# A change to a kernel

A Trainium2 kernel in raw Bass. Each change is traced through the code before it is run; then its result is given, and at the end why.

## The inputs

From the reference program:

~~~python
D_MODEL = 1024
BATCH = 1
SEQ = 512
DEPTH = 1
DEC_BATCH = 8
DEC_SEQ = 1
PAST_LEN = 2048
PAGE_SIZE = 128
H_A = 4
DK_A = 128
DV_A = 128
W_QK_A = H_A * DK_A
W_V_A = H_A * DV_A
C_CONV = 2 * W_QK_A + W_V_A
CONV_W = 4
CHUNK = 64
H_B = 8
HD_B = 64
W_B = H_B * HD_B
MOBA_BLOCK = 256
MOBA_TOPK = 3
Q_BLOCK = 64
ROPE_THETA = 500000.0
ROT_DIM = HD_B // 4
D_FF = 4 * D_MODEL
EPS = 1e-6
SPLIT_SIZES = (C_CONV, W_V_A, H_A, H_A, W_B, W_B, W_B, D_MODEL, D_MODEL)
N_IN = C_CONV + W_V_A + 2 * H_A + 3 * W_B + 2 * D_MODEL
F32 = jnp.float32
kernel_name = 'hybrid_gated_delta_moba_step'
_drawn_inputs = setup_inputs
def setup_inputs(seed: int = 0) -> dict:
    key = jax.random.key(seed)
    keys = jax.random.split(key, 20)
    n_pages = PAST_LEN // PAGE_SIZE
    n_pool = (DEC_BATCH * n_pages * 5) // 4
    def normal(k, shape, scale):
        return jax.random.normal(k, shape, F32) * scale
    def gain(k, shape):
        return 1.0 + normal(k, shape, 0.02)
    perm = jax.random.permutation(keys[4], n_pool)
    page_table = perm[:DEC_BATCH * n_pages].reshape(DEC_BATCH, n_pages).astype(jnp.int32)
    dt = jnp.exp(jax.random.uniform(keys[9], (DEPTH, H_A), F32, math.log(1e-3), math.log(1e-1)))
    return {
        'x_prompt': normal(keys[0], (BATCH, SEQ, D_MODEL), 1.0),
        'x_sample': normal(keys[1], (DEC_BATCH, DEC_SEQ, D_MODEL), 1.0),
        'cache_k': normal(keys[2], (DEPTH, n_pool, PAGE_SIZE, H_B, HD_B), 1.0),
        'cache_v': normal(keys[3], (DEPTH, n_pool, PAGE_SIZE, H_B, HD_B), 1.0),
        'page_table': page_table,
        'state_delta': normal(keys[5], (DEPTH, DEC_BATCH, H_A, DK_A, DV_A), 0.05),
        'state_conv': normal(keys[6], (DEPTH, DEC_BATCH, CONV_W - 1, C_CONV), 1.0),
        'norm1_w': gain(keys[7], (DEPTH, D_MODEL)),
        'w_in': normal(keys[8], (DEPTH, D_MODEL, N_IN), D_MODEL ** -0.5),
        'conv_w': normal(keys[10], (DEPTH, CONV_W, C_CONV), CONV_W ** -0.5),
        'a_log': jnp.log(jax.random.uniform(keys[11], (DEPTH, H_A), F32, 1.0, 16.0)),
        'dt_bias': dt + jnp.log(-jnp.expm1(-dt)),
        'delta_norm_w': gain(keys[12], (DEPTH, DV_A)),
        'w_proj_a': normal(keys[13], (DEPTH, W_V_A, D_MODEL), W_V_A ** -0.5),
        'w_proj_b': normal(keys[14], (DEPTH, W_B, D_MODEL), W_B ** -0.5),
        'w_out': normal(keys[15], (DEPTH, D_MODEL, D_MODEL), D_MODEL ** -0.5),
        'norm2_w': gain(keys[16], (DEPTH, D_MODEL)),
        'w_up': normal(keys[17], (DEPTH, D_MODEL, D_FF), D_MODEL ** -0.5),
        'w_down': normal(keys[18], (DEPTH, D_FF, D_MODEL), D_FF ** -0.5),
        'norm_f_w': gain(keys[19], (D_MODEL,)),
    }
def setup_inputs(seed=0):
    import zlib
    import numpy as np
    out = dict(_drawn_inputs(seed))
    spreads = {}
    factors = {'delta_norm_w': 65.478,
     'norm2_w': 9.353,
     'norm_f_w': 23.397,
     'cache_k': 4.447,
     'cache_v': 4.073}
    for name, (base, spread) in spreads.items():
        noise = np.random.default_rng([zlib.crc32(name.encode()), seed]).standard_normal(out[name].shape)
        drawn = base * np.exp(spread * noise) if base else spread * noise
        out[name] = jnp.asarray(drawn.astype(out[name].dtype))
    for name, factor in factors.items():
        out[name] = (out[name] * factor).astype(out[name].dtype)
    return out
~~~

## The kernel

This version passes the check below. Parts that the changes do not touch are left out, as marked.

~~~python
from contextlib import ExitStack
import numpy as np
import concourse.bass as bass
from concourse import mybir
ALU = mybir.AluOpType
ACT = mybir.ActivationFunctionType
AX = mybir.AxisListType
F32 = mybir.dt.float32
F32R = mybir.dt.float32r
I32 = mybir.dt.int32
U8 = mybir.dt.uint8
P = 128
DM = 1024
SEQ = 512
NS = 8
NT = SEQ + NS
# ... lines 17 to 19 left out
NPAGE = PAST // PAGE
# ... lines 21 to 23 left out
HB, DB = 8, 64
WB = HB * DB
# ... lines 26 to 36 left out
ATT_SCALE = DB ** -0.5
# ... lines 38 to 42 left out
N1 = len(UNITS1)
# ... lines 44 to 49 left out
K_ID, K_ONE, K_TRI, K_CAUS, K_STRICT, K_INCT, K_LT8, K_ROPE = 0, 128, 256, 384, 512, 640, 768, 832
K_N = K_ROPE + 5 * ROT
# ... lines 52 to 59 left out
def delta_order():
# ... lines 61 to 63 left out
    for i in range(n + LAG):
        if i < n:
            order.append(slots[0][i])
        if i >= LAG:
# ... lines 68 to 75 stand in the diff
    c = np.zeros((P, K_N), np.float32)
    c[:, K_ID:K_ID + P] = np.eye(P)
    c[:, K_ONE:K_ONE + P] = 1.0
    c[:, K_TRI:K_TRI + P] = i[:, None] <= i[None, :]
# ... lines 80 to 86 left out
    pos[:4] = np.arange(SEQ).reshape(4, P)
# ... lines 88 to 96 left out
class Link:
    def __init__(self, eng, sem):
        self.eng, self.sem, self.n = eng, sem, 0
    def __call__(self, ins):
        self.n = self.n + 1
        ins.then_inc(self.sem, 1)
        self.eng.wait_ge(self.sem, self.n)
def hybrid_step(nc, const_f, const_m, x_prompt, x_sample, cache_k, cache_v, page_table, state_delta, state_conv,
                norm1_w, w_in, conv_w, a_log, dt_bias, delta_norm_w, w_proj_a, w_proj_b, w_out, norm2_w,
# ... lines 106 to 111 stand in the diff
    with ExitStack() as ctx:
        pos = [16512]
        def at(name, shape, dt=F32, offset=None):
            size = int(np.prod(shape[1:])) * (1 if dt == U8 else 4)
            if offset is None:
                offset = pos[0]
                pos[0] += (size + 31) // 32 * 32
            return nc.alloc_sbuf_tensor_at(name, shape, dt, offset=offset)
        w_raw = at("w_raw", [P, 4, KT, P])
        v_high = at("v_high", [P, 2, 2 * WB], F32R, pos[0] - 16384)
        v_low = at("v_low", [P, 2, 2 * WB], F32R, pos[0] - 8192)
# ... lines 123 to 127 left out
        vb1 = at("vb1", [P, WB], F32, split_at + 12800)
        xh = at("xh", [P, KT, NT], F32R)
        xl = at("xl", [P, KT, NT], F32R)
        ht_at = pos[0]
# ... lines 132 to 134 left out
        cf = at("cf", [P, K_N])
        cm = at("cm", [P, 2, LEVELS, P], U8)
        fw = at("fw", [P, R_N])
# ... lines 138 to 175 left out
        qb = at("qb", [P, NS, WB], F32, r2)
# ... lines 177 to 183 left out
        mtqk = at("mtqk", [P, 4, 2 * WB], F32, r2 + 16640)
        junk = at("junk", [P, DM], F32, r2 + 16640)
        xn = at("xn", [P, 2, NT], F32, r2 + 16640 + 4096)
        r1 = pos[0]
        ring = at("ring", [P, 4, 2, WB], F32, r1)
        lg = at("lg", [P, NS, HB, NPAGE], F32, r1 + 16384)
        mtv = at("mtv", [P, 4, WB], F32, r1 + 20480)
        cmf = at("cmf", [P, 2, LEVELS, P], F32, r1 + 20480)
        vnew = at("vnew", [P, HA, DA], F32, r1 + 20480)
        st = at("st", [P, 2, HA, DA], F32, r1 + 22528)
        vb0 = at("vb0", [P, WB], F32, r1 + 26624)
        tm = at("tm", [P, NCH, CC], F32, r1 + 28672)
        xin = at("xin", [P, 5, DM], F32, r1 + 28672)
        wr = at("wr", [R_N, P], F32, r1 + 28672 + 20480)
        state = at("state", [P, NS * HA, DA], F32, r1 + 36864)
# ... lines 199 to 206 stand in the diff
        kt = at("kt", [P, 4, SEQ], F32, r1 + 69760)
        prob = at("prob", [P, 2, 512], F32, r1 + 77952)
        d0 = r1 + 61568
# ... lines 210 to 218 left out
        gate_b = at("gate_b", [P, 8, NT], F32, r1)
        mh = at("mh", [P, KT, NT], F32R, r1)
        ml = at("ml", [P, KT, NT], F32R, r1 + 16640)
        sga = at("sga", [P, NT], F32, r1 + 53248)
        sgb = at("sgb", [P, NT], F32, r1 + 55328)
        mx_ = at("mx_", [P, NT], F32, r1 + 57408)
        sqh = at("sqh", [P, 2, NT], F32, r1 + 33280)
        ssum = at("ssum", [P, NT], F32, r1 + 37440)
        rel = at("rel", [P, 2, NT], F32, r1 + 39520)
        uu = at("uu", [P, 2, NT], F32, r1 + 43680)
        wf = at("wf", [P, DM], F32, r1 + 61568)
        yy = at("yy", [P, 2, DM], F32, r1 + 65664)
        assert r1 + 82208 <= 229376, r1 + 82208
        ps = ctx.enter_context(nc.psum_tensor("ps", [P, 8 * 512], F32))
        def bank(b, n=512, rows=P):
            return ps[0:rows, b * 512:b * 512 + n]
        def unit_ps(b):
            return ps[:, b * 1024 + 256:b * 1024 + 256 + NT]
        ident, ones = cf[:, K_ID:K_ID + P], cf[:, K_ONE:K_ONE + P]
        def sem(name):
            return ctx.enter_context(nc.semaphore(name))
# ... lines 240 to 256 stand in the diff
            lv_e0 lv_e1 lv_e_out0 lv_e_out1 lv_d0 lv_d1 lv_d_out0 lv_d_out1 wt_sums wt_out vn_sums vn_new o_sums s_sums s_out osq_out on_ms on_root
            on_ready on_turned on_gated ona_h_out ona_l_out sm_t1 sm_outer sm_outer_out gate_out mix_ready
            mh_out ml_out h_out sq2_out ssum_ready hx_h hx_l rel_out relsq_out uu_ready uh_out ul_out yt_turned
# ... lines 260 to 266 stand in the diff
                sm_t1o sm_osq sm_oroot sm_oh os_h""".split(),
            "tensor": """fw_turned rb_sums scr_turned ba_turned tail_turned sel2_turned bias_sums den_sums gc_sums sm_sums
                sm_bsums sm_kv sm_o sm_osum ss_sums""".split(),
        }
        once_sem = {engine: sem(f"{engine}_steps") for engine in once}
        once_at = {name: (engine, i) for engine, steps in once.items() for i, name in enumerate(steps)}
        once_done = dict.fromkeys(once, 0)
        def did(name):
            engine, i = once_at[name]
            assert once_done[engine] == i, name
            once_done[engine] += 1
            return once_sem[engine], 1
        def done(name):
            engine, i = once_at[name]
            return once_sem[engine], i + 1
# ... lines 282 to 302 left out
        def split_high(act, u, base=0):
# ... lines 304 to 307 left out
            act.activation(w_high[:, u % 2], w_raw[:, s], ACT.Copy).then_inc(S_hi, 1)
# ... lines 309 to 333 left out
        def _(sp):
            sp.dma_start(cf[:], const_f).then_inc(id_landed, 16)
# ... lines 336 to 340 left out
            sp.dma_start(wr[R_CW:R_CW + 48, :], conv_w[0].rearrange("i (t p) -> (i t) p", p=P)).then_inc(c_landed, 16)
            sp.dma_start(wr[R_DN:R_DN + 1, :], delta_norm_w).then_inc(c_landed, 16)
            sp.dma_start(cmf[:], const_m.rearrange("p (a l c) -> p a l c", a=2, l=LEVELS)).then_inc(c_landed, 16)
            sp.dma_start(alog[:], bc(a_log, [P, HA])).then_inc(c_landed, 16)
            sp.dma_start(dtb[:], bc(dt_bias, [P, HA])).then_inc(c_landed, 16)
            sp.dma_start(scr[:], state_conv[0].rearrange("b i c -> (b i) c")).then_inc(c_landed, 16)
            sp.dma_start(pt[:], page_table.rearrange("b n -> (b n)").rearrange("(o n) -> o n", o=1)).then_inc(pt_landed, 16)
# ... lines 348 to 359 stand in the diff
                        sp.dma_start(ring[:, r % 4, i, :],
                                     cache[bass.ds(page, 1), :, :].rearrange("o l c -> l (o c)"))\
                            .then_inc(kv_landed[r % 4], 16)
# ... lines 363 to 365 left out
            for r in range(8):
                if r < 4:
                    sp.wait_ge(S["k_red"], GROUPS - 3 + r)
# ... lines 369 to 376 left out
            for u in range(U_GATE + 12, U_MLP):
                load_unit(sp, u)
                if u == U_GATE + 12:
                    sp.wait_ge(S["s_out"], NCH)
                    sp.dma_start(sd_prompt[0, 0].rearrange("h d e -> d h e"), st[:, NCH % 2]).then_inc(stored, 16)
                if u == U_MERGE + 4:
                    sp.wait_ge(S["sm_outer_out"], 8)
                    sp.dma_start(sd_sample[0].rearrange("b h d e -> d (b h) e"), state[:]).then_inc(stored, 16)
                if u >= U_OUT:
                    j = u - U_OUT
                    sp.wait_ge(S["mix_ready"], j + 1)
                    sp.dma_start(ht[:, j], ht_dram[:, j]).then_inc(ht_landed, 16)
# ... lines 389 to 399 left out
            sp.dma_start(wf[:], bc(norm_f_w.rearrange("(o n) -> o n", o=1), [P, DM])).then_inc(wf_landed, 16)
            for t in range(5):
                sp.wait_ge(S["y_out"], t + 1)
                if t < 4:
                    sp.dma_start(y_prompt[0, t * P:(t + 1) * P, :], yy[:, t % 2]).then_inc(stored, 16)
                else:
                    sp.dma_start(y_sample.rearrange("b s d -> (b s) d"), yy[0:NS, 0]).then_inc(stored, 16)
                if t < 3:
                    sp.wait_ge(stored, 16 * (4 + t))
            sp.wait_ge(stored, 16 * 8)
            sp.wait_ge(stored_kv, 16 * 4)
# ... lines 411 to 417 stand in the diff
                    g.tensor_tensor(ring[:, r % 4], ring[:, r % 4], bc(qb[:, b:b + 1, :], [P, 2, WB]), ALU.mult)\
                        .then_inc(S["k_prod"], 1)
            def by_head(ap):
                return ap.rearrange("p (h d) -> p h d", h=HA)
            def wide(ap):
                return bc(ap.rearrange("p (h o) -> p h o", o=1), [P, HA, DA])
# ... lines 424 to 432 left out
            for stage, c in delta_order():
                values(VALUES.get(stage.rstrip("0123456789"), 0))
                if stage == "turn":
                    q, k, vv = (by_head(tm[:, c, i * 512:(i + 1) * 512]) for i in range(3))
                    if c == 0:
                        g.wait_ge(*done("gate_ready"))
                        g.wait_ge(S["tm_out"], 12)
# ... lines 440 to 450 left out
        def _(act):
            A = act.activation
            link = Link(act, a_own)
            for t in range(5):
                n = P if t < 4 else NS
                act.wait_ge(x_landed[t], 16)
                if t == 0:
                    act.wait_ge(S["ms_ready"], 1)
                A(junk[0:n, :], xin[0:n, t, :], ACT.Square, accum_out=ss[0:n, t:t + 1]).then_inc(S["x_squares"], 1)
                act.wait_ge(S["x_squares"], t + 1)
                if t < 4:
                    load_unit(act, t)
            act.wait_ge(S["ms_ready"], 2)
            A(rstd[:], ss[:], ACT.Sqrt).then_inc(*did("root_ready"))
            act.wait_ge(*done("rb_sums"))
            A(rb[:], unit_ps(3), ACT.Copy).then_inc(*did("rb_out"))
            for k in range(KT):
                act.wait_ge(S["xn_ready"], k + 1)
                A(xh[:, k], xn[:, k % 2], ACT.Copy).then_inc(S["xh_out"], 1)
# ... lines 470 to 472 left out
            act.wait_ge(S["ht_out"], KT)
            act.dma_start(ht_dram, ht[:]).then_inc(ht_kept, 16)
            def turned_out(m):
                act.wait_ge(S["mq_turned"], m + 1)
                if m == 8:
                    act.wait_ge(*done("masks_out"))
                src = bank(4 + m % 2).rearrange("p (t c) -> p t c", t=4)
                dst = mtqk[:, :, m * P:(m + 1) * P] if m < 8 else mtv[:, :, (m - 8) * P:(m - 7) * P]
                A(dst, src, ACT.Copy).then_inc(S["mt_out"], 1)
            def conv_turned_out(j):
                act.wait_ge(S["tm_turned"], j + 1)
                A(tm[:, :, j * P:(j + 1) * P], bank(4 + j % 2).rearrange("p (t c) -> p t c", t=4), ACT.Copy)\
                    .then_inc(S["tm_out"], 1)
            def silu(j):
                act.wait_ge(S["conv_out"], j + 1)
                A(cvr[:, j % 2], cvr[:, j % 2], ACT.Silu).then_inc(S["silu_out"], 1)
            m_of = {u: (j if kind == "q" else 4 + j if kind == "k" else 8 + j)
                    for u, (kind, j, _) in enumerate(UNITS1) if kind in "qkv"}
            for u, (kind, j, _) in enumerate(UNITS1):
# ... lines 492 to 495 left out
                if kind in "qkv":
                    m = m_of[u]
                    if m >= 2:
                        act.wait_ge(S["mq_turned"], m - 1)
                    A(mq[:, m % 2], unit_ps(u % 2), ACT.Copy).then_inc(unit_out, 1)
                    if kind == "v":
                        act.wait_ge(unit_out, u + 1)
                        A(vnew_s[:, j], mq[:, m % 2, SEQ:NT], ACT.Copy).then_inc(S["vn_out"], 1)
                        act.wait_ge(S["vn_out"], j + 1)
                elif kind == "ba":
# ... lines 506 to 516 stand in the diff
                    if j >= 2:
                        conv_turned_out(j - 2)
                else:
                    A(zs[:, j], unit_ps(u % 2), ACT.Silu).then_inc(unit_out, 1)
                    if j == 0:
                        silu(11)
# ... lines 523 to 532 stand in the diff
                    act.wait_ge(S["rope_k"], 2)
                    act.dma_start(k_prompt[0, 0].rearrange("(t p) h d -> p t (h d)", p=P), mtqk[:, :, WB:])\
                        .then_inc(stored_kv, 16)
                    act.dma_start(k_sample[0].rearrange("b s h d -> (b s) (h d)"), mts[:, WB:2 * WB])\
                        .then_inc(stored_kv, 16)
                if u == 14:
                    A(beta[:], ba[:, :, 0:HA], ACT.Sigmoid).then_inc(*did("sig_out"))
                    link(A(alog[:], alog[:], ACT.Exp))
                    act.wait_ge(*done("sp_in"))
                    link(A(gt[:], gt[:], ACT.Exp, scale=-1.0))
                    A(gt[:], gt[:], ACT.Ln, bias=1.0).then_inc(*did("sp_out"))
                if u == 15:
                    act.wait_ge(S["mt_out"], 12)
                    act.wait_ge(S["mts_out"], 12)
                    act.dma_start(v_prompt[0, 0].rearrange("(t p) h d -> p t (h d)", p=P), mtv[:])\
# ... lines 548 to 553 stand in the diff
                    load_unit(act, u + 4)
                act.wait_ge(unit_done, u + 1)
                if n not in (6, 7):
                    split_high(act, u + 2)
# ... lines 558 to 574 stand in the diff
                    act.wait_ge(S["att_pv"], n - 1)
                M = (n // HB + 1) * P
                A(probt[:, n % 2, 0:M], bank(2 + n % 2, M), ACT.Copy).then_inc(S["pt_out"], 1)
            def attention_high(c):
                act.wait_ge(S["att_pv"], HB * (c + 1))
                A(onb_h[:, :, c * P:(c + 1) * P], bank(4).rearrange("p (t c) -> p t c", t=4),
                  ACT.Copy).then_inc(S["onb_h_out"], 1)
            for n in range(NA):
                q_t, h = divmod(n, HB)
                N = (q_t + 1) * P
                act.wait_ge(S["att_max"], n + 1)
                if n >= 2:
                    act.wait_ge(S["pt_turned"], n - 1)
                A(prob[:, n % 2, 0:N], score_bank(n, N), ACT.Exp, bias=nbias[:, n % 3:n % 3 + 1],
                  accum_out=rs[:, n:n + 1]).then_inc(S["att_exp"], 1)
# ... lines 590 to 601 left out
            act.wait_ge(S["k_prod"], GROUPS)
            A(cst[:], ps[0:3 + NS, 5 * 512:5 * 512 + CC], ACT.Copy).then_inc(*did("tail_out"))
            act.wait_ge(*done("tail_out"))
            act.dma_start(sc_prompt[0, 0], cst[0:3, :]).then_inc(stored_cs, 16)
            act.dma_start(sc_sample[0, :, 2, :], cst[3:3 + NS, :]).then_inc(stored_cs, 16)
# ... lines 607 to 609 left out
            A(lg[:], lg[:], ACT.Exp, scale=ATT_SCALE).then_inc(*did("lg_exp"))
            A(own[:], own[:], ACT.Exp, scale=ATT_SCALE).then_inc(*did("own_exp"))
# ... lines 612 to 620 left out
            A(wz[:, 0:2048].rearrange("p (b g a h) -> p b g a h", b=NS, g=NPAGE, a=2)[:, :, :, 0],
              lg[:].rearrange("p b h g -> p b g h"), ACT.Copy).then_inc(*did("wz_high"))
            A(wz[:, 2048:], cf[:, K_ONE:K_ONE + P], ACT.Copy).then_inc(*did("wz_end"))
# ... lines 624 to 640 left out
            for stage, c in delta_order():
# ... lines 642 to 656 left out
                elif stage == "turn":
                    act.wait_ge(S["q_turned"], c + 1)
                    A(Dm[:, p], by_head(bank(4 + 2 * p)), ACT.Copy).then_inc(S["qt_out"], 1)
                    act.wait_ge(S["ktr_turned"], c + 1)
                    A(Em[:, p], by_head(bank(5 + 2 * p)), ACT.Copy).then_inc(S["kt_out"], 1)
                    act.wait_ge(S["qg_turned"], c + 1)
                    A(qgt[:, p], by_head(bank(p)), ACT.Copy).then_inc(S["qgt_out"], 1)
                elif stage == "start":
                    act.wait_ge(S["e_turned"], c + 1)
                    A(Em[:, p], by_head(bank(4 + 2 * p)), ACT.Copy).then_inc(S["e_out"], 1)
# ... lines 667 to 708 left out
            A(knt[:], bank(5, DA, 32), ACT.Copy).then_inc(*did("sm_t1o"))
# ... lines 710 to 717 left out
            A(ona_h[:, :, SEQ:NT], s3[:, 0:32].rearrange("p (h b) -> p h b", h=HA), ACT.Copy).then_inc(*did("sm_oh"))
            act.wait_ge(*done("os_ready"))
            A(onb_h[:, :, SEQ:NT], s4[:, 0:32].rearrange("p (c b) -> p c b", c=4), ACT.Copy).then_inc(*did("os_h"))
            gate(15)
            for j in range(8):
                split_high(act, U_MERGE + j + 2)
                act.wait_ge(S["mix_ready"], j + 1)
                A(mh[:, j], mx_[:], ACT.Copy).then_inc(S["mh_out"], 1)
            for j in range(8):
# ... lines 727 to 731 left out
                A(xh[:, j], ht[:, j], ACT.Copy, scale=fw[:, R_N2 + j:R_N2 + j + 1]).then_inc(S["hx_h"], 1)
            def mlp(g, last=False):
                for i in range(16):
                    if 1 <= i <= 8:
                        act.wait_ge(S["uu_ready"], g * 8 + i)
                        A(mh[:, i - 1], uu[:, (i - 1) % 2], ACT.Copy).then_inc(S["uh_out"], 1)
                    if not (last and i >= 14):
                        split_high(act, U_MLP + i + 2, g * 16)
                    if i < 8:
                        act.wait_ge(unit_done, g * 16 + (U_MLP + i + 1))
                        A(rel[:, i % 2], unit_ps((U_MLP + i) % 2), ACT.Relu).then_inc(S["rel_out"], 1)
# ... lines 743 to 755 left out
        def _(v):
            link = Link(v, v_own)
            TT, TS, STT = v.tensor_tensor, v.tensor_scalar, v.scalar_tensor_tensor
            link(v.memset(ba[:], 0.0))
            v.memset(ss[:], 1.0).then_inc(S["ms_ready"], 1)
            for k in range(KT):
                v.wait_ge(S["xt_turned"], k + 1)
                v.tensor_copy(ht[:, k], unit_ps(k % 3)).then_inc(S["ht_out"], 1)
            v.wait_ge(S["ms_ready"], 1)
            v.wait_ge(S["x_squares"], 5)
            TS(ss[:], ss[:], 1.0 / DM, EPS, ALU.mult, ALU.add).then_inc(S["ms_ready"], 1)
            v.wait_ge(*done("root_ready"))
            v.reciprocal(rstd[:], rstd[:]).then_inc(*did("rstd_ready"))
            v.wait_ge(*done("fw_turned"))
            v.tensor_copy(fw[:], ps[:, 1024:1024 + R_N]).then_inc(*did("fw_out"))
            v.wait_ge(*done("fw_out"))
            v.wait_ge(*done("rb_out"))
            for k in range(KT + 1):
                if k < KT:
                    v.wait_ge(S["ht_out"], k + 1)
                    if k >= 2:
                        v.wait_ge(S["xl_out"], k - 1)
                        v.wait_ge(S["xh_out"], k - 1)
                    STT(xn[:, k % 2], ht[:, k], fw[:, R_N1 + k:R_N1 + k + 1], rb[:], ALU.mult, ALU.mult)\
                        .then_inc(S["xn_ready"], 1)
                if k > 0:
                    v.wait_ge(S["xh_out"], k)
                    TT(xl[:, k - 1], xn[:, (k - 1) % 2], xh[:, k - 1].bitcast(F32), ALU.subtract)\
                        .then_inc(S["xl_out"], 1)
# ... lines 785 to 787 left out
            for i in range(3):
                ins = v.tensor_copy(xp4[:, :, :, i],
                                    bank(6, 12 * 24).rearrange("p (t b i) -> p t b i", t=12, i=3)[:, :, :, i])
                if i == 2:
                    ins.then_inc(*did("scr_out"))
                else:
# ... lines 794 to 801 stand in the diff
                    v.wait_ge(S["k_prod"], i + 1)
                    v.tensor_reduce(lg[:, b, :, 2 * r:2 * r + 2].rearrange("p h g -> p g h"),
                                    ring[:, i % 4].rearrange("p g (h d) -> p g h d", d=DB), AX.X, ALU.add)\
                        .then_inc(S["k_red"], 1)
            rope = cf[:, K_ROPE:].rearrange("p (t c) -> p t c", t=5)
            def rotate(x, cos, sin, tmp):
# ... lines 808 to 814 left out
                return TT(x2, ts[2], ts[3], ALU.add)
            def sample_rotate(first):
                x = mts[:, first:first + WB].rearrange("b (h d) -> b h d", d=DB)
                cs = [bc(rope[0:NS, 4:5, o:o + HALF], [NS, HB, HALF]) for o in (0, HALF)]
# ... lines 819 to 834 stand in the diff
                if kind == "c":
                    conv(j)
                if u > 0 and UNITS1[u - 1][0] in "qkv":
                    m = (u - 1) - (1 if u - 1 > 4 else 0)
                    v.wait_ge(S["mq_turned"], m + 1)
                    v.tensor_copy(mts[:, m * P:(m + 1) * P], bank(6, P, NS)).then_inc(S["mts_out"], 1)
                if u == 4:
                    v.wait_ge(S["mts_out"], 4)
                    sample_rotate(0).then_inc(*did("rope_q"))
                if u == 5:
                    v.wait_ge(*done("ba_turned"))
                    link(v.tensor_copy(ba[:, 0:4, :], bank(7, 32).rearrange("p (t c) -> p t c", t=4)))
                    v.tensor_copy(ba[0:NS, 4, :], bank(7, 40, NS)[:, 32:40]).then_inc(*did("ba_out"))
                if u == 10:
                    v.wait_ge(S["mts_out"], 8)
# ... lines 850 to 855 stand in the diff
                        tmps = [t.rearrange("p t (h d) -> p t h d", d=HALF) for t in tmp]
                        xx = x[:, :, 8 * half:8 * half + 8, :]
                        c4 = [bc(rope[:, 0:4, o:o + HALF].rearrange("p t (o d) -> p t o d", o=1), [P, 4, HB, HALF])
                              for o in (0, HALF)]
                        quarter = [tmps[0][:, :, 0:8], tmps[0][:, :, 8:16], tmps[1][:, :, 0:8], tmps[1][:, :, 8:16]]
                        ins = rotate(xx, c4[0], c4[1], quarter)
                        if half:
                            ins.then_inc(S["rope_k"], 1)
                        else:
                            link(ins)
                    v.wait_ge(S["rope_k"], 2)
                    t = cvr[0:NS, 0]
                    link(TT(t, mts[:, 0:WB], mts[:, WB:2 * WB], ALU.mult))
                    v.tensor_reduce(own[:], t.rearrange("b (h d) -> b h d", d=DB), AX.X, ALU.add)\
                        .then_inc(*did("own_out"))
                    v.wait_ge(*done("own_out"))
                if u == 13:
                    link(TT(gg[:], ba[:, :, HA:], bc(dtb[:].rearrange("p (o h) -> p o h", o=1), [P, 5, HA]), ALU.add))
                    link(TS(gt[:], gg[:], -1.0, None, ALU.mult))
                    TT(gt[:], gg[:], gt[:], ALU.max).then_inc(*did("sp_in"))
                if u == 15:
                    v.wait_ge(*done("sp_out"))
                    link(TS(gg[:], gg[:], 0.0, None, ALU.max))
                    link(TT(gg[:], gg[:], gt[:], ALU.add))
                    link(TT(gg[:], gg[:], bc(alog[:].rearrange("p (o h) -> p o h", o=1), [P, 5, HA]), ALU.mult))
# ... lines 881 to 889 stand in the diff
                   onb_h[:, :, c * P:(c + 1) * P].bitcast(F32), ALU.subtract).then_inc(S["onb_l_out"], 1)
            def sums_inverse(n):
                v.wait_ge(S["att_exp"], n + 1)
                link(v.reciprocal(rrs[:, n % 2:n % 2 + 1], rs[:, n:n + 1]))
# ... lines 894 to 900 stand in the diff
                N = (q_t + 1) * P
                if n >= 2:
                    sums_inverse(n - 2)
                v.wait_ge(S["att_sums"], n + 1)
                link(TT(score_bank(n)[:, N - P:N], score_bank(n)[:, N - P:N], cf[:, K_CAUS:K_CAUS + P], ALU.add))
                if n >= 3:
                    v.wait_ge(S["att_exp"], n - 2)
                v.tensor_reduce(nbias[:, n % 3:n % 3 + 1], score_bank(n, N), AX.X, ALU.max, negate=True)\
                    .then_inc(S["att_max"], 1)
                if n_red < GROUPS:
                    reduce_keys(n_red, 1)
                    n_red += 1
# ... lines 913 to 924 left out
            for half in range(2):
# ... lines 926 to 928 left out
                ins = v.tensor_reduce(s1[:, 8 + 4 * half:12 + 4 * half], src, AX.X, ALU.add)
                if half:
                    ins.then_inc(*did("sel_red"))
# ... lines 932 to 935 left out
            v.wait_ge(S["k_prod"], GROUPS)
# ... lines 937 to 963 left out
            TT(bd8[:], bc(pmt[:, 0:1, :], [NS, NS, P]), bc(eye.rearrange("r (b o) -> r b o", o=1), [NS, NS, P]),
               ALU.mult).then_inc(*did("bias_ready"))
            v.wait_ge(*done("bias_sums"))
            TT(lg[:].rearrange("p b h g -> p (b h g)"), lg[:].rearrange("p b h g -> p (b h g)"), ps[:, 4 * 512:6 * 512],
               ALU.add).then_inc(*did("lg_biased"))
# ... lines 969 to 971 left out
            TT(s2[0:NS, :].rearrange("r (b h) -> r b h", b=NS), bc(own[:].rearrange("r (o h) -> r o h", o=1), [NS, NS, HB]),
               bc(eye.rearrange("r (b o) -> r b o", o=1), [NS, NS, HB]), ALU.mult).then_inc(*did("row_sums"))
# ... lines 974 to 980 left out
            for c in range(NCH):
                v.wait_ge(S["sq_out"], c + 1)
                v.tensor_reduce(qks[:, c], sq4[:, c], AX.X, ALU.add).then_inc(S["sq_red"], 1)
            v.wait_ge(S["sq_red"], NCH)
            TS(qks[:], qks[:], EPS, None, ALU.add).then_inc(*did("ssr_in"))
# ... lines 986 to 1031 left out
            for stage, c in delta_order():
# ... lines 1033 to 1054 left out
                elif stage == "products":
# ... lines 1056 to 1058 left out
                    for h in range(HA):
                        ins = STT(An[:, p, h], head4(bank(4 + 2 * p))[:, h], nbeta[:, c, h:h + 1], An[:, p, h],
# ... lines 1061 to 1079 left out
                elif stage == "new_state":
# ... lines 1081 to 1083 left out
                    else:
# ... lines 1085 to 1087 left out
                        for h in range(HA):
                            ins = STT(st[:, (c + 1) % 2, h], st[:, c % 2, h], glx[:, c, h:h + 1],
# ... lines 1090 to 1099 left out
                elif stage == "keep_out":
                    v.wait_ge(S["on_turned"], c + 1)
                    for h in range(HA):
                        ins = STT(An[:, p, h], head4(bank(4 + 2 * p))[:, h], fw[:, R_DN:R_DN + 1],
# ... lines 1104 to 1188 left out
            for j in range(8):
# ... lines 1190 to 1197 left out
                TT(mx_[:], sga[:], sgb[:], ALU.add).then_inc(S["mix_ready"], 1)
# ... lines 1199 to 1203 left out
            for j in range(8):
                v.wait_ge(unit_done, U_OUT + j + 1)
                v.wait_ge(ht_landed, 16 * (j + 1))
                TT(ht[:, j], unit_ps((U_OUT + j) % 2), ht[:, j], ALU.add).then_inc(S["h_out"], 1)
                split_low(v, U_OUT + j + 2)
                v.wait_ge(S["sq2_out"], j + 1)
                if j == 0:
                    v.wait_ge(stored, 48)
                    v.tensor_copy(ssum[:], sqh[:, 0]).then_inc(S["ssum_ready"], 1)
                else:
                    v.wait_ge(S["ssum_ready"], j)
                    TT(ssum[:], ssum[:], sqh[:, j % 2], ALU.add).then_inc(S["ssum_ready"], 1)
# ... lines 1216 to 1222 left out
            def mlp(g, last=False):
                for i in range(16):
# ... lines 1225 to 1228 left out
                    if i >= 8:
                        j = i - 8
                        v.wait_ge(unit_done, g * 16 + (U_MLP + i + 1))
                        TT(ht[:, j], unit_ps((U_MLP + i) % 2), ht[:, j], ALU.add).then_inc(S["h_out"], 1)
# ... lines 1233 to 1241 left out
            v.wait_ge(wf_landed, 16)
            for t in range(5):
                n = P if t < 4 else NS
                v.wait_ge(S["y_sq"], t + 1)
                TS(ss[0:n, t:t + 1], ss[0:n, t:t + 1], 1.0 / DM, EPS, ALU.mult, ALU.add).then_inc(S["y_ms"], 1)
                v.wait_ge(S["y_root"], t + 1)
                link(v.reciprocal(rstd[0:n, t:t + 1], rstd[0:n, t:t + 1]))
                if t >= 2:
                    v.wait_ge(stored, 16 * (2 + t))
# ... lines 1251 to 1253 left out
        def _(pe):
            mm, tr = pe.matmul, pe.transpose
            def turn4(dst_bank, srcs, n=P):
                for i, s in enumerate(srcs):
                    last = tr(bank(dst_bank)[:, i * P:(i + 1) * P], s, ident)
                return last
            pe.wait_ge(id_landed, 16)
            for t in range(5):
                pe.wait_ge(x_landed[t], 16)
            for k in range(KT):
                if k >= 3:
                    pe.wait_ge(S["ht_out"], k - 2)
# ... lines 1266 to 1268 left out
                last.then_inc(S["xt_turned"], 1)
            pe.wait_ge(S["ht_out"], KT)
            pe.wait_ge(c_landed, 16 * 8)
            tr(ps[:, 1024:1024 + R_N], wr[:], cf[0:R_N, K_ID:K_ID + R_N]).then_inc(*did("fw_turned"))
            pe.wait_ge(*done("rstd_ready"))
            for t in range(5):
                n = P if t < 4 else NS
                last = mm(unit_ps(3)[:, t * P:t * P + n], bc(rstd[0:n, t:t + 1], [n, P]),
                          cf[0:n, K_ID:K_ID + n], start=True, stop=True, skip_group_check=True)
            last.then_inc(*did("rb_sums"))
            pe.wait_ge(*done("rb_out"))
            for t in range(12):
                last = tr(bank(6)[:, t * 24:(t + 1) * 24], scr[:, t * P:(t + 1) * P], cf[0:24, K_ID:K_ID + 24])
            last.then_inc(*did("scr_turned"))
            def turn_moba(m):
                u = m if m < 4 else m + 1
                pe.wait_ge(unit_out, u + 1)
                if m >= 2:
                    pe.wait_ge(S["mt_out"], m - 1)
                if m >= 1:
# ... lines 1289 to 1296 stand in the diff
                pe.wait_ge(S["silu_out"], j + 1)
                if j >= 2:
                    pe.wait_ge(S["tm_out"], j - 1)
# ... lines 1300 to 1309 stand in the diff
                        .then_inc(unit_done, 1)
                else:
                    product(pe, u, unit_ps(u % 2), xh, xl).then_inc(unit_done, 1)
                if u == 5:
                    pe.wait_ge(unit_out, 5)
                    for t in range(5):
# ... lines 1316 to 1339 stand in the diff
                    pe.wait_ge(S_lo, u + 1)
                    if 0 < n < GATES_EARLY:
                        pe.wait_ge(S["gate_out"], n)
                    elif n >= GATES_EARLY + 2:
                        pe.wait_ge(S["gate_out"], n - 1)
                end = product(pe, u, gate_ps(n), xh[:, first:last], xl[:, first:last], range(first, last),
# ... lines 1346 to 1365 stand in the diff
            def turn_probs(n):
                pe.wait_ge(S["diag_out"], n + 1)
                pe.wait_ge(S["att_exp"], n + 1)
                if n >= 2:
                    pe.wait_ge(S["pt_out"], n - 1)
                for t in range(n // HB + 1):
                    last = mm(bank(2 + n % 2)[:, t * P:(t + 1) * P], prob[:, n % 2, t * P:(t + 1) * P], dg[:, n % 2],
                              start=True, stop=True, skip_group_check=True)
                last.then_inc(S["pt_turned"], 1)
            def pv_prompt(n):
# ... lines 1376 to 1379 left out
                if n == 0:
                    pe.wait_ge(S["tm_out"], 12)
# ... lines 1382 to 1409 left out
            pe.wait_ge(S["k_red"], GROUPS)
# ... lines 1411 to 1415 left out
            pe.wait_ge(*done("sel_red"))
# ... lines 1417 to 1419 left out
            pe.wait_ge(*done("bias_ready"))
# ... lines 1421 to 1430 left out
            pe.wait_ge(*done("gate_ready"))
# ... lines 1432 to 1444 left out
            def values(n):
                for g in range(values_done[0], min(values_done[0] + n, GROUPS)):
# ... lines 1447 to 1453 left out
                    for i in range(2):
                        first = (b * NPAGE + 2 * r + i) * 2 * HB
# ... lines 1456 to 1655 left out
~~~

## The check

Each version is built for the chip and then run in the instruction-level simulator with its race detector on. The run must end, and the outputs must be finite and agree with the reference within bounds. A version can fail by a data race, a semaphore race, a deadlock, NaN or inf, wrong values, a read of memory that it has not written, or a refusal by the build. The simulator fills memory that was never written with NaN and refuses most reads of bytes that still belong to an earlier tile. The race detector takes semaphore waits and drains, with what follows from them, as order. Queue order serves between TensorE's matmuls and transposes, except in the row-tile case below; on another engine it does not order a compute instruction's write after an earlier compute instruction's read, whatever the distance. It also counts as data races, when nothing orders them, two engines on one PSUM bank and 32-partition quadrant, reads included; two matmuls from different row tiles of one tiling mode into one bank and quadrant; and two Pool instructions in which different Q7 cores both read or both write the same 16 partitions, the cores being counted from each operand's start partition. A wait on an engine's compute instruction covers its earlier compute instructions. Most reads of SBUF or PSUM bytes last written under another tensor's name are refused, padding included.

## Change 1, to the kernel above

~~~diff
--- before.py
+++ after.py
@@ -68,8 +68,9 @@
             order.append(slots[1][i - LAG])
     return order
 GROUPS = NS * NPAGE // 2
-RED_STEP0 = 6
-RED_T1 = 2 * (N1 - RED_STEP0)
+U_C, U_Z, U_TURN = 13, 25, 17
+def keys_in_unit(u):
+    return 0 if u < 8 else 2 if u < U_C or u >= U_Z else 1 + u % 2
 R_N1, R_N2, R_CW, R_DN, R_N = 0, 8, 16, 64, 65
 def constants():
     i = np.arange(P)
@@ -106,6 +107,7 @@
                 w_up, w_down, norm_f_w, y_prompt, y_sample, k_prompt, v_prompt, sd_prompt, sc_prompt,
                 k_sample, v_sample, sd_sample, sc_sample):
     ht_dram = nc.dram_tensor("ht_dram", [P, KT, NT], F32, kind="Internal").ap()
+    qb_dram = nc.dram_tensor("qb_dram", [NS, WB], F32, kind="Internal").ap()
     xp, xs = x_prompt[0], x_sample.rearrange("b s d -> (b s) d")
     ck = cache_k[0].rearrange("n l h d -> n l (h d)")
     cv = cache_v[0].rearrange("n l h d -> n l (h d)")
@@ -199,8 +201,7 @@
         zs = at("zs", [P, 4, NT], F32, r1 + 53248)
         mts = at("mts", [NS, 3 * WB], F32, r1 + 61568)
         mq = at("mq", [P, 2, NT], F32, r1 + 67712)
-        pre = at("pre", [P, 2, 3 + SEQ], F32, r1 + 71872)
-        cvr = at("cvr", [P, 2, SEQ], F32, r1 + 76000)
+        cvr = at("cvr", [P, 2, SEQ], F32, ht_at + 2 * NT * 4)
         scr = at("scr", [3 * NS, CC], F32, r1 + 71872)
         baf = at("baf", [8, NT], F32, r1 + 80128)
         qt = at("qt", [P, 4, SEQ], F32, r1 + 61568)
@@ -240,17 +241,17 @@
         def bc(ap, shape):
             return ap.broadcast_to(shape)
         (c_landed, x_landed0, x_landed1, x_landed2, x_landed3, x_landed4, pt_landed, st_landed, stored, stored_kv,
-         stored_cs, wf_landed, ht_kept, ht_landed, id_landed) = [sem(n) for n in (
+         stored_cs, wf_landed, ht_kept, ht_landed, id_landed, qb_kept, qb_landed) = [sem(n) for n in (
             "c_landed", "x_landed0", "x_landed1", "x_landed2", "x_landed3", "x_landed4", "pt_landed", "st_landed",
-            "stored", "stored_kv", "stored_cs", "wf_landed", "ht_kept", "ht_landed", "id_landed")]
+            "stored", "stored_kv", "stored_cs", "wf_landed", "ht_kept", "ht_landed", "id_landed", "qb_kept", "qb_landed")]
         x_landed = [x_landed0, x_landed1, x_landed2, x_landed3, x_landed4]
         w_landed = [sem(f"w_landed{i}") for i in range(4)]
         kv_landed = [sem(f"kv_landed{i}") for i in range(4)]
         a_own, v_own, g_own = sem("a_own"), sem("v_own"), sem("g_own")
         w_split_hi, w_split_lo, unit_done = sem("w_split_hi"), sem("w_split_lo"), sem("unit_done")
         unit_out = sem("unit_out")
-        names = """x_squares ms_ready xt_turned ht_out xn_ready xh_out xl_out mq_turned mt_out mts_out vn_out qb_sums qb_out rope_k
-            k_prod k_red conv_out silu_out tm_turned tm_out qk_turned qk_out att_sums att_max att_exp pt_turned
+        names = """x_squares ms_ready xt_turned ht_out xn_ready xh_out xl_out mq_turned mt_out mts_out vn_out rope_k
+            k_prod k_red tap_out conv_out silu_out tm_turned tm_out qk_turned qk_out att_sums att_max att_exp pt_turned
             pt_out att_pv onb_h_out onb_l_out sel_turned pv_done sq_out sq_red gu_ready gb_sums
             dec_in dec_n dec_t gl_in gl_out q_scaled qg_scaled k_scaled k_ready q_turned qt_out qg_turned
             qgt_out ktr_turned kt_out kk_sums an_ready qk_sums qkt_ready d_ready e_turned e_out lv_q0 lv_q1 lv_q_out0 lv_q_out1
@@ -260,7 +261,7 @@
             y_sq y_ms y_root y_out v_scaled vb_masked vb_turned vb_out diag_out v_high_out v_low_pool v_low_dve""".split()
         S = {n: sem(n) for n in names}
         once = {
-            "vector": """rstd_ready fw_out scr_out masks_out pre_zero rope_q ba_out own_out sp_in gate_ready sel_red bias_ready
+            "vector": """rstd_ready fw_out scr_out masks_out rope_q ba_out own_out sp_in gate_ready sel_red bias_ready
                 lg_biased row_sums den_out gc_out ssr_in wz_low row_head sm_conv sm_ms sm_bd sm_decay sm_dlt sm_bdo
                 sm_oms sm_on os_ready os_l inv_ready""".split(),
             "scalar": """root_ready rb_out sig_out sp_out tail_out lg_exp own_exp egc_out ssr_out wz_high wz_end sm_silu sm_root sm_bdin
@@ -348,12 +349,20 @@
             sp.dma_start(sc_sample[0, :, 0:2, :], state_conv[0, :, 1:3, :]).then_inc(stored, 16)
             sp.wait_ge(pt_landed, 16)
             npool = cache_k.shape[1]
+            def keep_queries():
+                sp.wait_ge(*done("rope_q"))
+                sp.dma_start(qb_dram, mts[:, 0:WB]).then_inc(qb_kept, 16)
+                sp.wait_ge(qb_kept, 16)
+                sp.dma_start(qb[:].rearrange("p b c -> p (b c)"),
+                             bc(qb_dram.rearrange("(o b) c -> o (b c)", o=1), [P, NS * WB])).then_inc(qb_landed, 16)
             def stream(cache, first, base, b=None):
                 for r in range(8):
                     if b is not None:
                         taken, count = low_done(r + 4)
                         sp.wait_ge(taken, b * 4 + (count - 4))
                     elif r >= 4 or not first:
+                        if first and r == 4:
+                            keep_queries()
                         sp.wait_ge(S["k_red"], base + (r - 3))
                     for i in range(2):
                         page = sp.value_load(pt[0:1, bass.ds(base * 2 + (2 * r + i), 1)], min_val=0, max_val=npool - 1)
@@ -411,7 +420,7 @@
             sp.wait_ge(stored_cs, 16 * 2)
         @block.gpsimd
         def _(g):
-            g.wait_ge(S["qb_out"], NS)
+            g.wait_ge(qb_landed, 16)
             for b in range(NS):
                 for r in range(8):
                     g.wait_ge(kv_landed[r % 4], b * 64 + 32 * (r // 4 + 1))
@@ -506,11 +515,12 @@
                     A(baf[:], unit_ps(u % 2)[0:8, :], ACT.Copy).then_inc(unit_out, 1)
                 elif kind == "c":
                     if j == 0:
-                        act.wait_ge(*done("scr_out"))
-                        act.wait_ge(*done("pre_zero"))
+                        act.wait_ge(ht_kept, 16)
+                        act.wait_ge(*done("own_out"))
                     if j >= 2:
-                        act.wait_ge(S["conv_out"], j - 1)
-                    link(A(pre[:, j % 2, 3:3 + SEQ], unit_ps(u % 2)[:, 0:SEQ], ACT.Copy))
+                        act.wait_ge(S["tm_turned"], j - 1)
+                    A(cvr[:, j % 2], unit_ps(u % 2)[:, 0:SEQ], ACT.Copy,
+                      scale=fw[:, R_CW + 36 + j:R_CW + 37 + j]).then_inc(S["tap_out"], 1)
                     A(tail[:, j], unit_ps(u % 2)[:, SEQ - 3:NT], ACT.Copy).then_inc(unit_out, 1)
                     if j >= 1:
                         silu(j - 1)
@@ -523,10 +533,6 @@
                         conv_turned_out(10)
                     if j == 1:
                         conv_turned_out(11)
-                if u in (5, 6):
-                    for b in range(4 * (u - 5), 4 * (u - 5) + 4):
-                        act.wait_ge(S["qb_sums"], b + 1)
-                        A(qb[:, b], bank(4 + b % 4), ACT.Copy).then_inc(S["qb_out"], 1)
                 if u - 1 in m_of:
                     turned_out(m_of[u - 1])
                 if u == 11:
@@ -548,6 +554,16 @@
                         .then_inc(stored_kv, 16)
                     act.dma_start(v_sample[0].rearrange("b s h d -> (b s) (h d)"), mts[:, 2 * WB:])\
                         .then_inc(stored_kv, 16)
+                if U_TURN <= u < U_TURN + 8:
+                    if u == U_TURN:
+                        act.wait_ge(stored_kv, 64)
+                        act.wait_ge(*done("own_out"))
+                        act.wait_ge(qb_kept, 16)
+                        act.wait_ge(*done("ba_out"))
+                    n = u - U_TURN
+                    act.wait_ge(S["qk_turned"], n + 1)
+                    A((qt if n < 4 else kt)[:, n % 4], bank(6 + n % 2), ACT.Copy, scale=ATT_SCALE if n < 4 else 1.0)\
+                        .then_inc(S["qk_out"], 1)
             def gate(n):
                 u = U_GATE + n
                 if n < 4:
@@ -558,17 +574,7 @@
                 if n == 0:
                     act.wait_ge(ht_kept, 16)
                 A((gate_a if n < 8 else gate_b)[:, n % 8], gate_ps(n), ACT.Sigmoid).then_inc(S["gate_out"], 1)
-            act.wait_ge(stored_kv, 64)
-            act.wait_ge(*done("own_out"))
-            for n in range(8):
-                act.wait_ge(S["qk_turned"], n + 1)
-                if n == 0:
-                    act.wait_ge(S["conv_out"], 12)
-                    act.wait_ge(*done("ba_out"))
-                A((qt if n < 4 else kt)[:, n % 4], bank(n % 4), ACT.Copy, scale=ATT_SCALE if n < 4 else 1.0)\
-                    .then_inc(S["qk_out"], 1)
-                if n == 3:
-                    gate(0)
+            gate(0)
             def turned_probs(n):
                 act.wait_ge(S["pt_turned"], n + 1)
                 if n >= 2:
@@ -794,8 +800,6 @@
                     link(ins)
             v.wait_ge(c_landed, 16 * 8)
             v.tensor_copy(cm[:], cmf[:]).then_inc(*did("masks_out"))
-            v.wait_ge(*done("scr_out"))
-            v.memset(pre[:, :, 0:3], 0.0).then_inc(*did("pre_zero"))
             def reduce_keys(n0, n):
                 for i in range(n0, n0 + n):
                     b, r = divmod(i, 8)
@@ -819,16 +823,17 @@
                 tmp = [s[0:NS, :].rearrange("b (h d) -> b h d", d=HALF) for s in (s1, s2, s3, s4)]
                 return rotate(x, cs[0], cs[1], tmp)
             def conv(j):
-                u = 13 + j
+                u = U_C + j
+                v.wait_ge(S["tap_out"], j + 1)
                 v.wait_ge(unit_out, u + 1)
-                if j >= 2:
-                    v.wait_ge(S["tm_turned"], j - 1)
-                c, x = cvr[:, j % 2], pre[:, j % 2]
+                c, x = cvr[:, j % 2], unit_ps(u % 2)
                 w = [fw[:, R_CW + 12 * i + j:R_CW + 12 * i + j + 1] for i in range(CW)]
-                link(TS(c, x[:, 0:SEQ], w[0], None, ALU.mult))
-                link(STT(c, x[:, 1:1 + SEQ], w[1], c, ALU.mult, ALU.add))
-                link(STT(c, x[:, 2:2 + SEQ], w[2], c, ALU.mult, ALU.add))
-                STT(c, x[:, 3:3 + SEQ], w[3], c, ALU.mult, ALU.add).then_inc(S["conv_out"], 1)
+                for back in (1, 2, 3):
+                    ins = STT(c[:, back:SEQ], x[:, 0:SEQ - back], w[3 - back], c[:, back:SEQ], ALU.mult, ALU.add)
+                    if back < 3:
+                        link(ins)
+                    else:
+                        ins.then_inc(S["conv_out"], 1)
             n_red = 0
             for u, (kind, j, _) in enumerate(UNITS1):
                 split_low(v, u + 2)
@@ -850,6 +855,7 @@
                     v.wait_ge(*done("rope_q"))
                     sample_rotate(WB).then_inc(S["rope_k"], 1)
                     v.wait_ge(S["mt_out"], 8)
+                    v.wait_ge(ht_kept, 16)
                     x = mtqk[:].rearrange("p t (h d) -> p t h d", d=DB)
                     tmp = [cvr[:, 0].rearrange("p (t c) -> p t c", t=4), cvr[:, 1].rearrange("p (t c) -> p t c", t=4)]
                     for half in range(2):
@@ -881,9 +887,8 @@
                     link(TS(gg[:], gg[:], -1.0, None, ALU.mult))
                     v.wait_ge(*done("sig_out"))
                     TS(nbeta[:], beta[:], -1.0, None, ALU.mult).then_inc(*did("gate_ready"))
-                if u >= RED_STEP0:
-                    reduce_keys(n_red, 2)
-                    n_red += 2
+                reduce_keys(n_red, keys_in_unit(u))
+                n_red += keys_in_unit(u)
             def attention_low(c):
                 v.wait_ge(S["onb_h_out"], c + 1)
                 TT(onb_l[:, :, c * P:(c + 1) * P], bank(4).rearrange("p (t c) -> p t c", t=4),
@@ -894,7 +899,6 @@
                 if n >= 2:
                     v.wait_ge(S["pt_turned"], n - 1)
                 TS(dg[:, n % 2], ident, rrs[:, n % 2:n % 2 + 1], None, ALU.mult).then_inc(S["diag_out"], 1)
-            v.wait_ge(*done("own_out"))
             split_low(v, U_GATE + 2)
             for n in range(NA):
                 q_t, h = divmod(n, HB)
@@ -1289,8 +1293,6 @@
                     pe.wait_ge(S["mts_out"], m)
                 if m == 0:
                     pe.wait_ge(*done("scr_out"))
-                if m == 4:
-                    pe.wait_ge(S["qb_out"], NS)
                 turn4(4 + m % 2, [mq[:, m % 2, t * P:(t + 1) * P] for t in range(4)])
                 tr(bank(6, P, NS), mq[:, m % 2, SEQ:NT], ident).then_inc(S["mq_turned"], 1)
             def turn_conv(j):
@@ -1300,10 +1302,20 @@
                 else:
                     pe.wait_ge(S["mt_out"], 12)
                 turn4(4 + j % 2, [cvr[:, j % 2, t * P:(t + 1) * P] for t in range(4)]).then_inc(S["tm_turned"], 1)
+            def turn_moba_heads(n):
+                if n == 0:
+                    pe.wait_ge(S["mts_out"], 12)
+                    pe.wait_ge(*done("ba_out"))
+                    pe.wait_ge(S["rope_k"], 2)
+                if n >= 2:
+                    pe.wait_ge(S["qk_out"], n - 1)
+                turn4(6 + n % 2, [mtqk[:, t, n * P:(n + 1) * P] for t in range(4)]).then_inc(S["qk_turned"], 1)
             for u, (kind, j, _) in enumerate(UNITS1):
                 pe.wait_ge(S_lo, u + 1)
                 if u >= 2:
                     pe.wait_ge(unit_out, u - 1)
+                if U_C <= u - 2 < U_Z:
+                    pe.wait_ge(S["conv_out"], u - 1 - U_C)
                 if u == 0:
                     pe.wait_ge(S["ht_out"], KT)
                     product(pe, u, unit_ps(u % 2), xh, xl, before_k=lambda k: pe.wait_ge(S["xl_out"], k + 1))\
@@ -1316,24 +1328,14 @@
                         n = P if t < 4 else NS
                         last = tr(bank(7)[0:n, 8 * t:8 * t + 8], baf[:, t * P:t * P + n], cf[0:8, K_ID:K_ID + 8])
                     last.then_inc(*did("ba_turned"))
-                    pe.wait_ge(*done("rope_q"))
-                if u in (5, 6):
-                    for b in range(4 * (u - 5), 4 * (u - 5) + 4):
-                        if b == 0:
-                            pe.wait_ge(S["mt_out"], 4)
-                            pe.wait_ge(S["mts_out"], 4)
-                        if b == 3:
-                            pe.wait_ge(*done("ba_out"))
-                        if b >= 4:
-                            pe.wait_ge(S["qb_out"], b - 3)
-                        mm(bank(4 + b % 4), bc(cf[0:NS, K_ID + b:K_ID + b + 1], [NS, P]), mts[:, 0:WB],
-                           start=True, stop=True).then_inc(S["qb_sums"], 1)
                 if u >= 1 and UNITS1[u - 1][0] in "qkv":
                     turn_moba((u - 1) - (1 if u - 1 > 4 else 0))
                 if kind == "c" and j >= 2:
                     turn_conv(j - 2)
                 if kind == "z" and j < 2:
                     turn_conv(10 + j)
+                if U_TURN <= u < U_TURN + 8:
+                    turn_moba_heads(u - U_TURN)
             def gate(n, first=0, last=KT):
                 u = U_GATE + n
                 if first == 0:
@@ -1346,20 +1348,15 @@
                               whole=KT, first=first)
                 if last == KT:
                     end.then_inc(unit_done, 1)
+            pe.wait_ge(S["qk_out"], 8)
+            gate(0)
             pe.wait_ge(unit_out, N1)
-            pe.wait_ge(S["rope_k"], 2)
-            for n in range(8):
-                if n >= 4:
-                    pe.wait_ge(S["qk_out"], n - 3)
-                turn4(n % 4, [mtqk[:, t, n * P:(n + 1) * P] for t in range(4)]).then_inc(S["qk_turned"], 1)
-                if n == 3:
-                    gate(0)
             def scores(n):
                 q_t, h = divmod(n, HB)
                 r, N = slice(64 * (h % 2), 64 * (h % 2) + 64), (q_t + 1) * P
-                if n < 3:
-                    pe.wait_ge(S["qk_out"], 8)
-                else:
+                if n == 2:
+                    pe.wait_ge(S["tm_out"], 12)
+                if n >= 3:
                     pe.wait_ge(S["att_exp"], n - 2)
                 mm(score_bank(n, N), qt[r, h // 2, q_t * P:(q_t + 1) * P], kt[r, h // 2, 0:N], start=True, stop=True)\
                     .then_inc(S["att_sums"], 1)
~~~

### Trace

1. Hunks in order.
 - RED_STEP0 and RED_T1 go; keys_in_unit sets reductions per unit.
 - DRAM tensor qb_dram [8, 512] is added.
 - pre is removed; cvr moves to ht_at + 4160, 4096 bytes.
 - Semaphores: qb_sums and qb_out leave; tap_out, qb_kept and qb_landed arrive. pre_zero leaves the vector step list.
 - SP gains keep_queries at r == 4 of the first key stream; Pool waits qb_landed.
 - ACT writes the newest tap into cvr. Its qb copies go, and qt/kt copies move to u = 17..24.
 - Vector drops the pre memset, waits ht_kept before the cvr scratch, and convolves from PSUM.
 - PE drops the qb matmuls, waits conv_out before reusing a unit bank, and turns heads in banks 6/7 at u = 17..24. gate(0) moves, and scores get new waits.

2. Reduction count. U_C = 13 and U_Z = 25 match 4 q, 1 ba, 4 k, 4 v, 12 c; zs has 4 tiles, so N1 = 29. Units 8..12 give 10, units 13..24 give 6·2 + 6·1 = 18, units 25..28 give 8: 36 in all. GROUPS = 64, and the 32-trip attention loop adds one while `n_red < GROUPS`, reaching 64 at n = 27. `pe.wait_ge(S["k_red"], GROUPS)` is met.

3. Query broadcast. The last write of mts[:, 0:512] is sample_rotate(0), which increments rope_q. SP waits it, stores to qb_dram, waits qb_kept 16 and only then issues the broadcast read. The Trainium skill's DMA page asks for exactly that wait between two dependent DMAs. The source [1, 4096] broadcast over 128 partitions fills qb [P, 8·512] in b, c order, as the old matmuls did. Pool waits qb_landed 16. Later mts writes at m ≥ 4 and sample_rotate(WB) touch other columns. Other users of bytes at r2 before u = 5 are in omitted lines; nothing printed sits there.

4. Can SP block? The call at r == 4 is inside `elif r >= 4 or not first`, after four ring slots were filled unconditionally. rope_q comes at vector u = 4, before any key reduction, and the printed waits in that vector part do not depend on the key stream. The first reduction is at u = 8; Pool needs qb_landed, which needs only rope_q. No cycle.

5. New cvr bytes: ht tiles 2 and 3. The readers of ht are the ACT-issued ht_dram DMA and Vector's STT into xn. The first cvr write is Vector's rope scratch, now after `v.wait_ge(ht_kept, 16)`. Vector's own ht reads are ordered too: ACT's xh copy waits xn_ready and Vector waits xh_out. The tap copy at j = 0 waits ht_kept and own_out; own_out covers the scratch reads and `t = cvr[0:NS, 0]`. If gate_a lies over ht, as its ht_kept wait suggests, tiles 2 and 3 are written by ACT after conv_turned_out(11), which waited tm_turned 12. That closes reuse.

6. Does ACT see fw before the tap scale? own_out is later than fw_out on the same Vector counter, so its wait covers it. The scale column R_CW + 36 + j is w[3]. Copy with a per-partition scale also stands at `hx_h`, and the ScalarE page allows such a scale operand.

7. Convolution values. c[t] starts as w3·x[t]; back = 1, 2, 3 add w2·x[t-1], w1·x[t-2], w0·x[t-3] into c[back:]. Absent terms are the old zero padding. Each STT has one PSUM tensor input, x, and SBUF c; output equals in1 exactly. link orders the first two, and the third increments conv_out. The PSUM page's one-PSUM-input limit holds.

8. PSUM conflict between ACT and Vector on the unit bank? ACT reads twice: tap_out, then tail with unit_out. Vector waits tap_out j+1 and unit_out u+1, so both reads are over. PE rewrites that pair of banks at u+2: at u = 15 it waits conv_out 1, at u = 20 conv_out 6, at u = 26 conv_out 12. unit_ps(0) is banks 0/1 and unit_ps(1) banks 2/3, so the neighbouring unit is disjoint.

9. cvr slot rotation. At j = 2 ACT waits tm_turned 1; PE's turn_conv(0) waits silu_out 1, whose silu waited conv_out 1. All uses of slot 0 precede the write. At j = 11 it waits tm_turned 10, i.e. turn_conv(9), same slot. PE issues turn_conv(j-2) in the same unit u as ACT's wait, after product u, needing silu(j-2) from ACT's unit u-1 and tm_out from an earlier unit. No deadlock; at j = 0 and 1 there is no such wait.

10. qt/kt written early. qt covers r1+61568..69760, over mts and part of mq; kt covers 69760..77952, over the rest of mq and most of scr.
 - mts readers: two of the four output DMAs (stored_kv 64, two issued at u = 11 and two at 15), the qb_dram store (qb_kept), and Vector (own_out). All are waited at u = 17.
 - mq: ACT's turned_out(11) waited mq_turned 12, covering PE reads; its own vnew_s read closed by vn_out.
 - scr: the explicit scr_out wait is gone. own_out is later on that counter, covering it; PE's scr turn feeds Vector's scr_out copies (the wait on scr_turned is in omitted lines, unchanged).
 - The old pre and cvr no longer have users there. prob starts at 77952 and reaches baf at 80128; ba_out follows ba_turned, PE's last baf read.

11. Head turns in banks 6/7. The last bank 6 reader is Vector's m = 11 mts copy, met by mts_out 12. The bank 7 reader is the ba copy, met by ba_out. mtqk is final at rope_k 2. For n = 2 PE waits qk_out 1, for n = 7 qk_out 6, the same bank each time. ACT takes turn n in unit 17+n, and PE needs nothing later from ACT to issue it. The last is u = 24. turn_conv keeps banks 4/5, disjoint. The removed qb_out wait guarded banks 4..7; bank 4 at m = 4 still has mt_out 3.

12. gate(0) before unit_out 29: can gate_ps(0) overlap a z unit? gate_ps is in omitted lines. The former code issued gate(0) with banks 0..3 full of turned heads still being read, so it must be among banks 4..7. If it is 6/7, qk_out 8 clears it. If it touched 4/5, tm_out 12 would matter. Scores, PV and the wait at n = 2 point to 4 and 5 being used by attention while early gates are open, so 6/7 follows. Its weights need S_lo 30, given by split_low(29) in vector unit 27.

13. scores. qk_out 8 is now waited before gate(0). unit_out 29 is an ACT increment after conv_turned_out(11), so it also covers reads of banks 4/5, and conv_out 12 covered Vector's reads of 0..3. The n == 2 wait on tm_out 12 is consistent. Banks 2/3 for turned probabilities are likewise free.

14. Names and semaphores. did order in Vector is scr_out, masks_out, rope_q, ba_out, own_out, as in the list. The net is one extra semaphore; the printed names sum to about 150. The dropped own_out wait before attention already occurred at the reduction in the same engine. Each new semaphore has one source and full-count waits.

15. Forecast: no printed line leaves a fault. The riskiest new access is Vector's direct read of the unit bank beside ACT and PE, closed by `v.wait_ge(unit_out, u + 1)` and `pe.wait_ge(S["conv_out"], u - 1 - U_C)`. Remaining doubt lies in the unseen gate_ps and overlays at r2 and ht_at.

Verdict before the run: it passes the check (chance of passing: 86 in 100).

### Result

The version passed the check. It also gave the right result on a Trainium2 chip.

## Why change 1 passed

A near version failed with a data race:

~~~text
PsumBankConflict: PSUM bank conflict (core 0): DVE READ(ps) and the earlier Activation READ(ps) both use PSUM bank 3, partitions 0-31, and nothing orders them: the earlier instruction is Activation instruction #102 and engine DVE is only synchronized with Activation instructions through #101.
Prior Instruction I-2099 : ACT Activation out=[dt.float32@tail_80_set:[[132, 128], [1, 11]]] in=[dt.float32@ps_set+1789:[[4096, 128], [1, 11]], 0, 1, 0] func=ActivationFunctionType.Copy  update:S[unit_out]++1
[cut]
~~~

From that version to this one:

~~~diff
--- before.py
+++ after.py
@@ -826,4 +826,5 @@
                 u = U_C + j
                 v.wait_ge(S["tap_out"], j + 1)
+                v.wait_ge(unit_out, u + 1)
                 c, x = cvr[:, j % 2], unit_ps(u % 2)
                 w = [fw[:, R_CW + 12 * i + j:R_CW + 12 * i + j + 1] for i in range(CW)]
~~~

The tightest spot is the unit bank, which Vector's `conv` now reads directly instead of a copy in `pre`. ACT reads that bank twice: the tap copy increments `tap_out`, then the `tail` copy increments `unit_out`. Vector must wait for the second, and `v.wait_ge(unit_out, u + 1)` does so.

The near version lacks only that line and keeps `v.wait_ge(S["tap_out"], j + 1)`. Its message names the `tail` copy, which reads from element 1789 = 1024 + 256 + 509. That is `unit_ps(1)` from column SEQ - 3, in bank 3 (1536 to 2047). Vector was ordered only through ACT instruction #101, likely the tap copy, while #102 was still open. The Vector read is likely one of the STTs: the first reads x columns 0 to 510, elements 1280 to 1790, so it enters bank 3 as well.

The rule is in the stated check, the message and the Trainium skill's PSUM page: two engines on one bank and quadrant need an order, even when both only read. The near version on a chip: not run.

On the other side, PE's `pe.wait_ge(S["conv_out"], u - 1 - U_C)` keeps the product two units later off a bank Vector still reads. No run removes that line.

The trace in hindsight. The forecast was right. Step 8 decided it: it found ACT's two reads and Vector's wait on both counters, and step 15 named that line as the riskiest access. The near version's message confirms the choice. Recounted: conv_out is waited at 1, 6 and 12 in units 15, 20 and 26; reductions are 10 + 18 + 8 = 36, and the remaining 28 end at n = 27. Step 12 inferred the banks of `gate_ps(0)`, step 5 guessed at gate_a over ht, and steps 3 and 10 touched on left-out lines. The passing run settles those doubts for the simulator, without proving the exact banks guessed; the chip run shows a right result.

To carry over. When an engine begins to read a PSUM bank directly that another engine also reads, check that its wait covers that engine's last read of the bank, not just the one producing the needed value, and that the next writer of the bank waits for the new reader.
